# A change to a kernel

A Trainium2 kernel in raw Bass. Each change is traced through the code before it is run; then its result is given, and at the end why.

## The inputs

From the reference program:

~~~python
D_MODEL = 1024
BATCH = 1
SEQ = 256
DEPTH = 2
N_BRANCH = 4
ROPE_THETA = 500000.0
NORM_EPS = 1e-6
NEG_INF = -1e30
QBLOCK = 128
MAX_POS_OFFSET = 1024
A_GROUPS = 4
A_GROUP_DIM = 64
A_WIDTH = A_GROUPS * A_GROUP_DIM
A_CHUNK = 128
B_HEADS = 4
B_HEAD_DIM = 64
B_WIDTH = B_HEADS * B_HEAD_DIM
B_ROT_DIM = B_HEAD_DIM // 4
MOBA_BLOCK = 256
MOBA_TOPK = 3
MOBA_QCHUNK = 64
C_HEADS = 4
C_Q_RANK = 192
C_KV_RANK = 128
C_NOPE_DIM = 64
C_ROPE_DIM = 32
C_V_DIM = 64
C_QK_DIM = C_NOPE_DIM + C_ROPE_DIM
C_WIDTH = C_HEADS * C_V_DIM
D_WIDTH = 256
D_CONV = 31
FFN_DIM = 2816
N_EXPERTS = 8
TOP_K = 2
EXPERT_DIM = 1408
EXPERT_ROWS = 512
N_DENSE = (DEPTH + 1) // 2
N_MOE = DEPTH // 2
GATE_COLS = N_BRANCH * D_MODEL
A_COLS = 2 * A_WIDTH
B_COLS = 3 * B_WIDTH
C_COLS = C_Q_RANK + C_KV_RANK + C_ROPE_DIM
D_COLS = 2 * D_WIDTH
IN_COLS = GATE_COLS + A_COLS + B_COLS + C_COLS + D_COLS
kernel_name = 'hybrid_gated_gmlp_moba_mla_conv_moe_trunk'
~~~

The reference program's inputs, by name, type and shape:

~~~text
x: float32 [1, 256, 1024]
positions: int32 [1, 256]
attn_norm: float32 [2, 1024]
ffn_norm: float32 [2, 1024]
w_in: float32 [2, 1024, 6240]
a_ln_g: float32 [2, 256]
a_ln_b: float32 [2, 256]
a_ws: float32 [2, 4, 128, 128]
a_bs: float32 [2, 4, 128]
b_qn: float32 [2, 64]
b_kn: float32 [2, 64]
c_cq_norm: float32 [2, 192]
c_ckv_norm: float32 [2, 128]
c_w_uq: float32 [2, 192, 384]
c_w_ukv: float32 [2, 128, 512]
c_qn: float32 [2, 96]
c_kn: float32 [2, 96]
d_conv_w: float32 [2, 31, 256]
d_conv_b: float32 [2, 256]
d_ln_g: float32 [2, 256]
d_ln_b: float32 [2, 256]
w_branch: float32 [2, 4, 256, 1024]
w_out: float32 [2, 1024, 1024]
ffn_w_gate: float32 [1, 1024, 2816]
ffn_w_up: float32 [1, 1024, 2816]
ffn_w_down: float32 [1, 2816, 1024]
moe_router: float32 [1, 1024, 8]
moe_router_b: float32 [1, 8]
moe_w_gate: float32 [1, 8, 1024, 1408]
moe_w_up: float32 [1, 8, 1024, 1408]
moe_w_down: float32 [1, 8, 1408, 1024]
~~~

## The kernel

This version passes the check below. Parts that the changes do not touch are left out, as marked.

~~~python
from contextlib import ExitStack
import numpy as np
import concourse.bass as bass
from concourse import mybir
F32 = mybir.dt.float32
F32R = mybir.dt.float32r
I32 = mybir.dt.int32
U32 = mybir.dt.uint32
ALU = mybir.AluOpType
ACT = mybir.ActivationFunctionType
AX_X = mybir.AxisListType.X
P = 128
D = 1024
T = 256
MT = T // P
KD = D // P
DEPTH = 2
NB = 4
BW = 256
HEADS = 4
HD = 64
B_ROT = 16
CQ, CKV, CR = 192, 128, 32
C_QK = HD + CR
D_CONV = 31
FFN = 2816
NE = 8
EDIM = 1408
GATES = NB * D
# ... lines 30 to 33 left out
A_U, A_V = 0, BW
B_Q, B_K, B_V = 2 * BW, 3 * BW, 4 * BW
C_Q = 5 * BW
C_R = C_Q + CQ + CKV
D_A = C_R + CR
D_G = D_A + BW
PIECE = 2048
HALF = PIECE // 2
RING = 3
ERING = 6
CHUNKS = [(D_A, 512), (C_Q, 352), (A_U, 512), (B_Q, 384), (B_Q + 384, 384)]
# ... lines 45 to 54 left out
FFN_BASE = MIX_PIECES
# ... lines 56 to 63 left out
def ffn_piece(kind, i, part=0):
    first = FFN_BASE if i == 0 else FFN_BASE + 4 + 6 * (i - 1)
# ... lines 66 to 75 left out
def piece_half(s):
    if s < GATE0:
        return 2 * CHUNKS[s // 2][1]
    return HALF // 2 if s < W0 and (s - GATE0) % 3 == 2 else HALF
def h_order(k):
    return [(m, g) for g in range(2) for m in range(MT)] if k == 0 else [(m, g) for m in range(MT) for g in range(2)]
# ... lines 82 to 94 left out
def expert_half(j):
    kind, st, part = ORDER[j]
    if kind != "d":
        return 2 * ESTEPS[st]
    return (ESTEPS[st] // P - 2) * D // 2 if part else D
INPUTS = ['x', 'positions', 'attn_norm', 'ffn_norm', 'w_in', 'a_ln_g', 'a_ln_b', 'a_ws', 'a_bs', 'b_qn', 'b_kn',
# ... lines 101 to 107 stand in the diff
        top = [base]
        def place(name, shape, dt=F32):
            n = 4 * int(np.prod(shape[1:]))
            t = nc.alloc_sbuf_tensor_at(name, shape, dt, offset=top[0])
            top[0] += (n + 31) // 32 * 32
            return t
        x = place("x", [P, MT, D])
        h = place("h", [P, MT * D])
        hTh = place("hTh", [P, KD, T], F32R)
        hTl = place("hTl", [P, KD, T], F32R)
# ... lines 118 to 120 left out
        whi = [place(f"whi{i}", [P, HALF], F32R) for i in range(PARTS)]
        wlo = [place(f"wlo{i}", [P, HALF], F32R) for i in range(PARTS)]
        ym = place("ym", [P, MT, D])
        gain = place("gain", [P, D])
        ident = place("ident", [P, P])
        tri384 = place("tri384", [P, 384])
        upper = place("upper", [P, P])
# ... lines 128 to 130 left out
        eps = place("eps", [P, 1])
# ... lines 132 to 143 left out
        posi = place("posi", [P, MT], I32)
# ... lines 145 to 147 left out
        stat = place("stat", [P, 64])
# ... lines 149 to 162 left out
        wsr = place("wsr", [P, 4, P])
        cwr = place("cwr", [P, BW])
        bgain = place("bgain", [P, 2, HD])
        cqkgain = place("cqkgain", [P, 2, C_QK])
        cngain = place("cngain", [P, CQ + CKV])
        again = place("again", [P, 2, BW])
        dcol = place("dcol", [P, 3, 2])
        abs_ = place("abs_", [P, 4])
# ... lines 171 to 224 left out
        ystage = gain
        yrows = nc.dram_tensor("yrows", (PASSES * P, D), F32).ap()
        ypass = yrows.rearrange("(e p) d -> e p d", p=P)
        tokrow = [[t[:, m, :].bitcast(F32) for m in range(MT)] for t in (htokh, htokl)]
        hm = h[:, :].rearrange("p (m d) -> p m d", m=MT)
        scr0, scr1 = h[:, 0:D], h[:, D:2 * D]
# ... lines 231 to 234 left out
        yTl = oTl[:, :, :, :].rearrange("p n k t -> p (n k) t")
        ysq = ym[:, :, :].rearrange("p m d -> p (m d)")
        cn = scr1[:, 0:MT * 320].rearrange("p (m c) -> p m c", m=MT)
        kc = scr1[:, 0:MT * HEADS * C_QK].rearrange("p (m c) -> p m c", m=MT)
# ... lines 239 to 245 stand in the diff
        hi_done, lo_done, w_used = sem("hi_done"), sem("lo_done"), sem("w_used")
        const_ready = sem("const_ready")
        pool_seq, dve_seq, act_seq = sem("pool_seq"), sem("dve_seq"), sem("act_seq")
        gain0_in, gain_in, gain_free = sem("gain0_in"), sem("gain_in"), sem("gain_free")
        param_in = sem("param_in")
        layer_done = sem("layer_done")
        x_new = sem("x_new")
        rms_root, rstd_ready, h_ready = sem("rms_root"), sem("rstd_ready"), sem("h_ready")
        hT_mm, hT_hi, hT_lo = sem("hT_mm"), sem("hT_hi"), sem("hT_lo")
# ... lines 255 to 297 left out
        class Piece:
            def __init__(self, first, i=0, per_round=0, experts=False):
                self.number = first + per_round * i
                self.first = first
                if experts:
                    j = first - MOE_BASE
                    self.slot = j % ERING
                    before = len([q for q in range(MOE_BASE) if (q + OFFSET) % RING == self.slot])
                    self.landed = 16 * (PASS_PIECES // ERING) * i + 16 * (before + j // ERING + 1)
                    self.raw = ering[self.slot]
                    self.depth = ERING
                else:
                    self.slot = (first + OFFSET) % RING
                    self.landed = (16 * (per_round // RING) * i
                                   + 16 * ((first - (self.slot - OFFSET) % RING) // RING + 1))
                    self.raw = ring[self.slot]
# ... lines 314 to 322 stand in the diff
        def split_lo(eng, pc, n=HALF, halves=(0, 1)):
            for hf in halves:
                eng.wait_ge(hi_done, 2 * pc.number + hf + 1)
                q = pc.part(hf)
                nc.vector.tensor_tensor(wlo[q][:, 0:n], pc.raw[:, hf * n:(hf + 1) * n],
                                        whi[q][:, 0:n].bitcast(F32), ALU.subtract).then_inc(lo_done, 1)
        def w_half(eng, pc, hf, n, cols):
            eng.wait_ge(lo_done, 2 * pc.number + hf + 1)
            q = pc.part(hf)
            return (whi[q][:, 0:n].rearrange("p (k c) -> p k c", c=cols),
                    wlo[q][:, 0:n].rearrange("p (k c) -> p k c", c=cols))
        def mm3(o, sh, sl, wh, wl, start, stop):
            nc.tensor.matmul(o, sh, wh, start=start, stop=False)
            nc.tensor.matmul(o, sh, wl, start=False, stop=False)
            return nc.tensor.matmul(o, sl, wh, start=False, stop=stop)
        def mixer_pieces(l):
            b = (MIX_PIECES + FPIECES) * l
            return [Piece(b + i) for i in range(MIX_PIECES)]
        def after_mixer(l, j):
            return Piece(FFN_BASE + j) if l == 0 else Piece(MOE_BASE + j, 0, PASS_PIECES, experts=True)
        n_chunk = len(CHUNKS)
# ... lines 344 to 352 stand in the diff
                dst = pc.raw[:, 0:k * cols].rearrange("p (k c) -> p k c", c=cols)
                sp.dma_start(dst, src).then_inc(raw_in[pc.slot], 16)
            def mixer_stream(l):
                pcs = mixer_pieces(l)
# ... lines 357 to 362 stand in the diff
                    g0 = D * n + 512 * c
                    for part in range(2):
                        fetch(pcs[gate_piece(j) + part], w[:, 4 * part:4 * part + 4, g0:g0 + 512], 4, 512)
                    wb = a['w_branch'][l, n].rearrange("(k p) n -> p k n", p=P)
                    fetch(pcs[branch_piece(j)], wb[:, :, 512 * c:512 * (c + 1)], 2, 512)
                wo = a['w_out'][l].rearrange("(k p) n -> p k n", p=P)
                for j in range(4):
                    fetch(pcs[W0 + j], wo[:, 2 * j:2 * j + 2, :], 2, D)
# ... lines 371 to 374 left out
            for i, n in enumerate(FWIDTHS):
# ... lines 376 to 387 left out
            def expert_stream(p, e):
                sp.wait_ge(lo_done, 2 * MOE_BASE)
                for j, (kind, st, part) in enumerate(ORDER):
                    n = ESTEPS[st]
                    pc = Piece(MOE_BASE + j, p, PASS_PIECES, experts=True)
                    if j == RING:
                        sp.wait_ge(layer_done, 2)
                    if kind == "d":
                        k0 = 512 // P * st + 2 * part
                        nk = n // P - 2 if part else 2
                        src = ed[bass.ds(e, 1), :, k0:k0 + nk, :].rearrange("e p k n -> (e p) k n")
                        fetch(pc, src, nk, D)
                    else:
                        w = eg if kind == "g" else eu
                        src = w[bass.ds(e, 1), :, 4 * part:4 * part + 4, 512 * st:512 * st + n]
                        fetch(pc, src.rearrange("e p k n -> (e p) k n"), 4, n)
            with sp.Fori(0, NE - 1) as p:
                expert_stream(p, p)
            sp.wait_ge(tab_ready, 1)
            last_pass = sp.value_load(lasti[0:1, 0:1], min_val=NE - 1, max_val=PASSES - 1)
            with sp.Fori(NE - 1, last_pass + 1) as p:
                e = sp.value_load(eidi[0:1, bass.ds(p, 1)], min_val=0, max_val=NE - 1)
                expert_stream(p, e)
            for c in range(2):
                for m in range(MT):
                    cols = slice(512 * c, 512 * (c + 1))
                    sp.wait_ge(sca_add, 2 * c + m + 1)
                    sp.dma_start(out[0, P * m:P * (m + 1), cols], x[:, m, cols]).then_inc(out_done, 16)
# ... lines 416 to 448 stand in the diff
            nc.gpsimd.memset(ones[:, :], 1.0)
            nc.gpsimd.memset(fold[:, :], 0.0)
            nc.gpsimd.memset(mean_w[:, :], 1.0 / BW)
            nc.gpsimd.memset(eps[:, :], EPS)
# ... lines 453 to 460 stand in the diff
            nc.gpsimd.affine_select(out=upper[:, :], in_=upper[:, :], compare_op=ALU.is_ge, fill=0.0, base=0,
# ... lines 462 to 468 stand in the diff
            pool.wait_ge(pool_seq, 5)
            nc.gpsimd.affine_select(out=fold[:, :], in_=fold[:, :], compare_op=ALU.not_equal, fill=1.0, base=0,
                                    pattern=[[-1, NE]], channel_multiplier=1).then_inc(pool_seq, 1)
            pool.wait_ge(pool_seq, 6)
            nc.gpsimd.affine_select(out=fold[:, :], in_=fold[:, :], compare_op=ALU.not_equal, fill=1.0, base=-NE,
                                    pattern=[[-1, NE]], channel_multiplier=1)
            nc.gpsimd.affine_select(out=before_e[:, :, :], in_=before_e[:, :, :], compare_op=ALU.is_gt, fill=0.0,
                                    base=0, pattern=[[1, NE], [-1, NE]], channel_multiplier=0).then_inc(iota_ready, 1)
            pool.dma_start(wr[:, :, :], a['moe_router'][0].rearrange("(k p) e -> p k e", p=P)).then_inc(router_in, 16)
            pool.dma_start(rbias[:, :], a['moe_router_b'][0:1, :].to_broadcast([P, NE])).then_inc(router_in, 16)
            pool.wait_ge(raw_in[Piece(9).slot], Piece(9).landed)
# ... lines 480 to 484 left out
            for e in range(NE - 1, PASSES):
                pool.dma_start(ypass[e].rearrange("p (k c) -> p k c", c=P),
                               ones[:, :].unsqueeze(1).to_broadcast([P, D // P, P])).then_inc(fill_in, 16)
# ... lines 488 to 493 left out
                                            bass.IndirectOffsetOnAxis(ap=trowi[:, c, m:m + 1], axis=0)
                                            ).then_inc(tokrow_in[MT * c + m], 16)
        @block.tensor
# ... lines 497 to 503 stand in the diff
                    for j in range(4):
                        last = nc.tensor.transpose(bank[h_bank(k, m, g)][:, P * j:P * (j + 1)],
# ... lines 506 to 512 stand in the diff
                for c in range(2):
                    last = nc.tensor.transpose(bank[6][:, 32 * c:32 * c + D_CONV], cwr[0:D_CONV, P * c:P * (c + 1)],
                                               ident[0:D_CONV, 0:D_CONV])
                last.then_inc(wprep_mm, 1)
            def c_latent_T(l):
                pe.wait_ge(cn_ready, l + 1)
                pe.wait_ge(zpad_ready, l + 1)
                for m in range(MT):
                    o = P * m
                    nc.tensor.transpose(bank[4][:, o:o + P], cn[:, m, 0:P], ident[:, :])
                    nc.tensor.transpose(bank[4][:, 256 + o:256 + o + P], cn[:, m, CQ:CQ + CKV], ident[:, :])
                    last = nc.tensor.transpose(bank[5][0:CQ - P, o:o + P], cn[:, m, P:CQ], ident[:, :])
                last.then_inc(cnT_mm, 1)
# ... lines 526 to 531 stand in the diff
                    nc.tensor.matmul(bank[4 + m][:, 0:384], cT[0:CQ - P, 2, t], uq[0:CQ - P, 1, :], start=False,
                                     stop=True)
                    last = nc.tensor.matmul(bank[6 + m][:, :], cT[:, 1, t], ukv[:, :], start=True, stop=True)
                last.then_inc(up_mm, 1)
            def c_qkT(l):
                pe.wait_ge(cqk_ready, l + 1)
                pe.wait_ge(az_ev, l + 1)
                for w, src in enumerate((ctq, kc)):
                    if w:
                        pe.wait_ge(o_lo[0], l + 1)
                    for hd in range(HEADS):
                        for m in range(MT):
                            b = bank[4 + 2 * w + hd // 2]
                            o = T * (hd % 2) + P * m
                            last = nc.tensor.transpose(b[0:C_QK, o:o + P], src[:, m, C_QK * hd:C_QK * (hd + 1)],
# ... lines 547 to 597 left out
            def d_zT(l):
                pe.wait_ge(hT_lo, 8 * l + 4)
# ... lines 600 to 627 left out
            def by_tokens(pc, hn, n, per_half, out_bank, norm, part):
                w = []
                for m in range(MT):
                    pe.wait_ge(hT_lo, 4 * norm + 2 * m + part + 1)
                    t = slice(P * m, P * (m + 1))
                    for hf in range(2):
# ... lines 634 to 639 left out
                        if m == 1:
                            last.then_inc(w_used, 1)
                    if m == 0 and part == 0:
                        transposed_h(norm, [(1, 1)])
            def tile_by_tile(pc, k, tokens, norm):
                w = [w_half(pe, pc, hf, HALF, D) for hf in range(2)]
                for m in range(MT):
                    for c in range(2):
                        for hf in range(2):
# ... lines 649 to 652 left out
                            if m == 1 and c == 1:
                                last.then_inc(w_used, 1)
# ... lines 655 to 658 left out
            def mixer(l):
                pcs = mixer_pieces(l)
                def columns(s, part, n, b):
                    for hf in range(2):
                        wh, wl = w_half(pe, pcs[s], hf, 2 * n, n)
                        for i in range(2):
                            k = 4 * part + 2 * hf + i
                            for m in range(MT):
                                t = slice(P * m, P * (m + 1))
# ... lines 668 to 673 stand in the diff
                        pe.wait_ge(o_lo[BRANCH_ORDER[i]], l + 1)
                    if j == 0:
                        pe.wait_ge(prj_ev, n_chunk * l + 5)
                    else:
                        pe.wait_ge(br_ev, 2 * STEPS * l + 2 * j)
                    for k in range(2):
                        wh, wl = w_half(pe, pcs[branch_piece(j)], k, 512, 512)
                        for m in range(MT):
                            t = slice(P * m, P * (m + 1))
                            last = mm3(bank[m][:, :], oTh[:, i, k, t], oTl[:, i, k, t], wh[:, 0, :], wl[:, 0, :],
                                       k == 0, k == 1)
                        last.then_inc(w_used, 1)
# ... lines 686 to 694 left out
                def out_piece(j):
# ... lines 696 to 700 left out
                    for hf in range(2):
                        wh, wl = w_half(pe, pcs[W0 + j], hf, HALF, D)
# ... lines 703 to 709 left out
                        last.then_inc(w_used, 1)
# ... lines 711 to 742 left out
                    if s == 31:
                        merged_T(0)
                    if s == 34:
                        merged_T(1)
# ... lines 747 to 753 stand in the diff
                            by_tokens(pcs[part], 2 * n, n, 2, 0, 2, part)
                        else:
                            columns(2 * ci + part, part, n, 2 * (ci % 2))
                        small(2 * ci + part)
# ... lines 758 to 772 left out
            def ffn():
                def gate_up(kind, i, b):
                    n = FWIDTHS[i]
                    kk = HALF // n
                    for part in range(n // 256):
# ... lines 778 to 781 left out
                        for hf in range(2):
                            wh, wl = w_half(pe, pc, hf, HALF, n)
# ... lines 784 to 789 left out
                            last.then_inc(w_used, 1)
# ... lines 791 to 799 left out
                def down(i, part):
                    pe.wait_ge(aT_lo, 2 * i + part + 1)
                    pc = Piece(ffn_piece("d", i, part))
                    for hf in range(2):
                        wh, wl = w_half(pe, pc, hf, HALF, D)
# ... lines 805 to 811 left out
                        last.then_inc(w_used, 1)
# ... lines 813 to 828 left out
            def router():
                idle_products(3)
                pe.wait_ge(wr_lo, 1)
                for k in range(KD):
                    if k % 4 == 0:
                        pe.wait_ge(hT_lo, 14 + k // 2)
# ... lines 835 to 907 left out
            def expert_pass(p, q, side, before=None, more=True):
                first = before is None
                def gate_up_part(pc, st, part, out_bank):
# ... lines 911 to 913 left out
                    for hf in range(2):
                        wh, wl = w_half(pe, pc, hf, 2 * n, n)
# ... lines 916 to 919 left out
                        last.then_inc(w_used, 1)
                def down_part(pc, st, part):
# ... lines 922 to 928 left out
                    for hf in range(2):
                        wh, wl = w_half(pe, pc, hf, HALF // 2 if one else HALF, 512)
# ... lines 931 to 935 left out
                        last.then_inc(w_used, 1)
                def last_down():
# ... lines 938 to 940 left out
                    for c in range(2):
                        for k in range(3):
                            pc = Piece(MOE_BASE + PASS_PIECES - 2 + k // 2, p, PASS_PIECES, experts=True)
                            hf = c if k == 2 else k
                            wh, wl = w_half(pe, pc, hf, HALF // 2 if k == 2 else HALF, 512)
# ... lines 946 to 955 left out
                for j, (kind, st, part) in enumerate(ORDER):
# ... lines 957 to 961 left out
                    if kind == "d":
# ... lines 963 to 968 left out
                        continue
                    if kind == "u" and part == 0 and st == 1:
                        pe.wait_ge(e_act, ES * p + 1)
                    if kind == "g" and part == 0:
# ... lines 973 to 976 left out
                        elif not first:
# ... lines 978 to 980 left out
                        if not more:
                            slot_rows(side)
                        turn(0)
# ... lines 984 to 992 stand in the diff
            ffn()
            transposed_h(2, [(0, 1), (1, 0)])
            mixer(1)
# ... lines 996 to 998 left out
            idle_products(4)
# ... lines 1000 to 1008 left out
        def _(act_e):
            own = [0]
            def link(ins):
                own[0] += 1
                ins.then_inc(act_seq, 1)
                act_e.wait_ge(act_seq, own[0])
            def square_sum(k, m):
                return nc.scalar.activation(ym[:, m, :], x[:, m, :], ACT.Square, accum_out=ssum[:, m:m + 1])
            def norm_upper(k, first, n):
                for m, g in h_order(k)[first:first + n]:
                    act_e.wait_ge(hT_mm, h_count(k, m, g))
                    nc.scalar.copy(hTh[:, 4 * g:4 * g + 4, P * m:P * (m + 1)],
# ... lines 1021 to 1030 stand in the diff
                    square_sum(k, 0)
                    for i in range(4):
                        if i == 3 and k < 3:
                            split_hi(act_e, piece, piece_half(1) if k == 2 else HALF)
                        norm_upper(k, i, 1)
                link(square_sum(k, 1))
                nc.scalar.activation(rstd[:, 0, :], ssum[:, :], ACT.Sqrt, bias=eps[:, 0:1],
                                     scale=1.0 / D).then_inc(rms_root, 1)
            def attention_exp(l, which, m):
                if m == 0:
                    act_e.wait_ge(mx_ready, 2 * l + which + 1)
                for hd in range(HEADS):
                    seg = probs[:, hd, 0:P] if m == 0 else probs[:, hd, P:384]
                    last = nc.scalar.activation(seg, seg, ACT.Exp, bias=stat[:, 4 * m + hd:4 * m + hd + 1],
                                                accum_out=stat[:, 8 + 4 * m + hd:9 + 4 * m + hd])
# ... lines 1046 to 1052 left out
            def o_upper(l, i, b):
                n = BRANCH_ORDER[i]
                act_e.wait_ge(o_mm[n], l + 1)
                nc.scalar.copy(oTh[:, i, :, :], bank[b][:, :].rearrange("p (c t) -> p c t", t=T)).then_inc(o_hi[n], 1)
            def mixer(l):
                pcs = mixer_pieces(l)
                def chunk_ev(ci):
                    c0, n = CHUNKS[ci]
                    act_e.wait_ge(w_used, 2 * pcs[2 * ci + 1].number + 2)
# ... lines 1062 to 1077 left out
                def up_evict():
# ... lines 1079 to 1091 left out
                    nc.scalar.copy(v4[:, 1, :, HD:2 * HD], kv[1][:, :, HD:2 * HD]).then_inc(up_ev, 1)
                def gate_ev(j):
                    act_e.wait_ge(w_used, 2 * pcs[gate_piece(j) + 1].number + 2)
# ... lines 1095 to 1104 left out
                for s in range(MIX_PIECES):
# ... lines 1106 to 1117 left out
                    if s == 4:
                        act_e.wait_ge(cms, l + 1)
                        nc.scalar.activation(stat[:, 16:18], stat[:, 16:18], ACT.Sqrt, bias=eps[:, 0:1], scale=1.0 / CQ)
                        nc.scalar.activation(stat[:, 18:20], stat[:, 18:20], ACT.Sqrt, bias=eps[:, 0:1],
                                             scale=1.0 / CKV).then_inc(cms_root, 1)
                    if s == 5:
                        act_e.wait_ge(cnT_mm, l + 1)
                        nc.scalar.copy(cT[:, 0:2, :], bank[4][:, :].rearrange("p (c t) -> p c t", t=T))
                        nc.scalar.copy(cT[0:CQ - P, 2, :], bank[5][0:CQ - P, 0:T]).then_inc(cnT_ev, 1)
                        chunk_ev(2)
                    if s == 6:
                        act_e.wait_ge(ams, l + 1)
                        nc.scalar.activation(stat[:, 40:44:2], stat[:, 41:45:2], ACT.Sqrt,
                                             bias=eps[:, 0:1]).then_inc(ams_root, 1)
                        up_evict()
                    if s == 7:
                        chunk_ev(3)
                        act_e.wait_ge(qms, l + 1)
                        nc.scalar.activation(stat[:, 20:36], stat[:, 20:36], ACT.Sqrt, bias=eps[:, 0:1],
                                             scale=1.0 / C_QK).then_inc(qms_root, 1)
# ... lines 1138 to 1142 left out
                    if s == 10:
                        act_e.wait_ge(bms, l + 1)
                        nc.scalar.activation(stat[:, 20:36], stat[:, 20:36], ACT.Sqrt, bias=eps[:, 0:1],
                                             scale=1.0 / HD).then_inc(bms_root, 1)
# ... lines 1147 to 1174 left out
                    if s == 26:
                        act_e.wait_ge(dvar_mm, l + 1)
                        nc.scalar.activation(dsd, bank[7][:, 0:T], ACT.Sqrt, bias=eps[:, 0:1]).then_inc(dms_root, 1)
# ... lines 1178 to 1180 left out
                    if s == 28:
                        act_e.wait_ge(do_ready, l + 1)
                        nc.scalar.copy(oTh[:, 3, :, :], dacc[:, :, :]).then_inc(o_hi[3], 1)
# ... lines 1184 to 1191 left out
            def ffn():
                def silu(i, b):
                    act_e.wait_ge(w_used, 2 * Piece(ffn_piece("g", i, FWIDTHS[i] // 256 - 1)).number + 2)
# ... lines 1195 to 1216 left out
            def expert_pass(p, q, side, before=None, more=True):
                first = before is None
                def pc(j):
                    return Piece(MOE_BASE + j, p, PASS_PIECES, experts=True)
                def turned(st):
                    act_e.wait_ge(e_aT_mm, ES * p + st + 1)
                    n = ESTEPS[st]
                    nc.scalar.copy(eaTh[st % 2][:, 0:n], bank[4][:, 0:n]).then_inc(e_aT_hi, 1)
# ... lines 1225 to 1228 left out
                for j, (kind, st, part) in enumerate(ORDER):
                    if j + 2 < PASS_PIECES:
                        split_hi(act_e, pc(j + 2), expert_half(j + 2))
                    if kind == "g" and part == 0 and st == 1 and not more:
                        act_e.wait_ge(y_out, 16 * before + 16)
                        nc.scalar.copy(rowmark[:, :], eps[:, :]).then_inc(rows_landed, 1)
                    if kind == "g" and part:
                        n = ESTEPS[st]
                        act_e.wait_ge(w_used, 2 * pc(j).number + 2)
                        nc.scalar.activation(esig[:, 0:n], bank[2][:, 0:n], ACT.Silu).then_inc(e_sig, 1)
                    if kind == "g" and part == 0 and st == 1:
                        if not more:
                            act_e.wait_ge(pick_mm, 1)
                            nc.scalar.copy(pickT[:, :], bank[7][:, 0:T]).then_inc(pickT_ev, 1)
# ... lines 1243 to 1252 left out
            def rows_out(q):
                act_e.wait_ge(w_used, 2 * (MOE_BASE + PASS_PIECES) + 2 * PASS_PIECES * q)
                for c in range(2):
                    nc.scalar.copy(ystage[:, 512 * c:512 * (c + 1)], bank[c][:, :]).then_inc(y_hi, 1)
# ... lines 1257 to 1259 left out
            def gathered_upper(q, part, b):
                act_e.wait_ge(gat_mm, 4 * q + part + 1)
                nc.scalar.copy(hTh[:, 2 * part:2 * part + 2, :],
                               bank[b][:, :].rearrange("p (k t) -> p k t", t=T)).then_inc(gat_hi, 1)
            def rows_upper():
                act_e.wait_ge(wslot_ready, 1)
                act_e.wait_ge(y_mm, 1)
# ... lines 1267 to 1274 stand in the diff
            nc.scalar.activation(cosT[:, :, :], cosT[:, :, :], ACT.Sin).then_inc(trig_ready, 1)
            mixer(0)
            token_norm(1, after_mixer(0, 1))
            act_e.wait_ge(router_in, 32)
            nc.scalar.copy(wrh, wr[:, :, :]).then_inc(wr_hi, 1)
            ffn()
            token_norm(2, Piece(FFN_BASE + FPIECES + 1))
# ... lines 1282 to 1284 left out
            nc.scalar.copy(lgT[0:2 * NE, :], bank[7][0:2 * NE, 0:T]).then_inc(lgT_ev, 1)
            act_e.wait_ge(rstd_ready, 4)
            for m in range(MT):
                nc.scalar.mul(htokh[:, m, :], hm[:, m, :], rstd[:, 1, m:m + 1]).then_inc(tok_hi, 1)
# ... lines 1289 to 1303 left out
        def _(dve):
            own = [0]
            def link(ins):
                own[0] += 1
                ins.then_inc(dve_seq, 1)
                dve.wait_ge(dve_seq, own[0])
            V = nc.vector
            def lower_hT(k, groups):
                for m, g in groups:
                    dve.wait_ge(hT_hi, h_count(k, m, g))
                    o = slice(P * m, P * (m + 1))
# ... lines 1315 to 1327 stand in the diff
                        for c in range(2):
                            if m == 0 or c == 0:
                                dve.wait_ge(tile_done, 3 * stage - 2 + 2 * m + c)
                            else:
                                dve.wait_ge(w_used, 2 * last_piece.number + 2)
                            cols = slice(512 * c, 512 * (c + 1))
                            o = x[:, m, cols]
                            V.tensor_tensor(o, o, bank[sum_bank(k, m, c)][:, :], ALU.add).then_inc(x_new, 1)
                            dve.wait_ge(x_new, 4 * (k - 1) + 2 * m + c + 1)
                            V.tensor_tensor(hm[:, m, cols], o, gain[:, cols], ALU.mult).then_inc(h_ready, 1)
                            if k < 3 and m == 1 and c == 0:
# ... lines 1339 to 1346 stand in the diff
                    lower_hT(k, [(0, 0), (1, 0), (0, 1), (1, 1)])
                else:
                    lower_hT(k, [(0, 1), (1, 0)])
                    split_lo(dve, piece, piece_half(1) if k == 2 else HALF)
                    lower_hT(k, [(1, 1)])
# ... lines 1352 to 1386 left out
            def prep(l):
                dve.wait_ge(wprep_mm, l + 1)
                V.tensor_tensor(wsT[:, :, :], bank[7][:, :].rearrange("p (g t) -> p g t", t=P),
                                upper[:, :].unsqueeze(1).to_broadcast([P, 4, P]), ALU.mult)
                V.memset(zpad[:, :, 0:D_CONV - 1], 0.0)
                V.tensor_copy(cw[:, :, :], bank[6][:, 0:64].rearrange("p (c j) -> p c j", c=2)[:, :, 0:D_CONV]
                              ).then_inc(wprep_ev, 1)
            def c_norm_latents(l):
                dve.wait_ge(c_sq, l + 1)
                lat = prj[:, :, C_Q:C_Q + 320]
                sq = scr0[:, 0:640].rearrange("p (m c) -> p m c", m=MT)
                V.tensor_reduce(stat[:, 16:18], sq[:, :, 0:CQ], AX_X, ALU.add)
# ... lines 1399 to 1405 stand in the diff
                    last = V.scalar_tensor_tensor(out=cn[:, m, CQ:320], in0=lat[:, m, CQ:320],
                                                  scalar=stat[:, 18 + m:19 + m], in1=cngain[:, CQ:320],
                                                  op0=ALU.mult, op1=ALU.mult)
                last.then_inc(cn_ready, 1)
            def c_sum_qk(l):
                dve.wait_ge(up_ev, l + 1)
                for w in range(2):
                    sq = ysq[:, 768 * w:768 * (w + 1)].rearrange("p (m h c) -> p m h c", m=MT, h=HEADS)
                    dst = stat[:, 20 + 8 * w:28 + 8 * w].rearrange("p (m h) -> p m h", m=MT)
                    last = V.tensor_reduce(dst, sq, AX_X, ALU.add)
# ... lines 1416 to 1425 left out
            def c_rotate_qk(l):
# ... lines 1427 to 1430 left out
                for w, src in enumerate((ctq[:, :, :], kc)):
                    src = src.rearrange("p m (h c) -> p (m h) c", h=HEADS)
# ... lines 1433 to 1443 left out
            def b_rotate_qk(l):
                qk = prj[:, :, B_Q:B_Q + 512]
# ... lines 1446 to 1450 left out
                for m in range(MT):
                    src = qk[:, m, :].rearrange("p (w h c) -> p w h c", w=2, h=HEADS)
# ... lines 1453 to 1457 left out
            def softmax_start(l, which):
# ... lines 1459 to 1466 left out
                V.tensor_reduce(stat[:, 4:8], probs[:, :, P:384], AX_X, ALU.max, negate=True).then_inc(mx_ready, 1)
# ... lines 1468 to 1480 left out
            def a_norm(l):
                dve.wait_ge(prj_ev, n_chunk * l + 3)
                for m in range(MT):
                    V.bn_stats(stat[:, 46 + 6 * m:52 + 6 * m], prj[:, m, A_V:A_V + BW])
                link(V.engine_nop())
                for m in range(MT):
                    last = V.bn_aggr(stat[:, 40 + 2 * m:42 + 2 * m], stat[:, 46 + 6 * m:52 + 6 * m])
                link(last)
# ... lines 1489 to 1494 stand in the diff
                link(last)
                v = prj[:, :, A_V:A_V + BW]
                link(V.tensor_tensor(v, v, again[:, 0, :].unsqueeze(1).to_broadcast([P, MT, BW]), ALU.mult))
                V.tensor_tensor(v, v, again[:, 1, :].unsqueeze(1).to_broadcast([P, MT, BW]),
                                ALU.add).then_inc(vln_ready, 1)
            def a_gate(l):
                dve.wait_ge(az_mm, l + 1)
                z = bank[4][:, :].rearrange("p (m c) -> p m c", m=MT)
                for g in range(4):
                    u = prj[:, :, A_U + HD * g:A_U + HD * (g + 1)]
                    last = V.scalar_tensor_tensor(out=u, in0=z[:, :, HD * g:HD * (g + 1)], scalar=abs_[:, g:g + 1],
# ... lines 1506 to 1546 left out
            def merge(l, j, pc):
                i, c = j // 2, j % 2
                dve.wait_ge(gate_sig, 2 * STEPS * l + 2 * j + 2)
                dve.wait_ge(w_used, 2 * pc.number + 2)
# ... lines 1551 to 1569 left out
            def mixer(l):
                pcs = mixer_pieces(l)
# ... lines 1572 to 1633 left out
            def ffn():
                def gated(i, b):
                    n = FWIDTHS[i]
                    for m in range(MT):
                        dve.wait_ge(sig_ready, 2 * i + m + 1)
                        if m == 0:
                            dve.wait_ge(w_used, 2 * Piece(ffn_piece("u", i, n // 256 - 1)).number + 2)
# ... lines 1641 to 1768 left out
            def expert_pass(p, q, side, before=None, more=True):
                first = before is None
# ... lines 1771 to 1777 left out
                def product(j, st):
                    n = ESTEPS[st]
                    dve.wait_ge(w_used, 2 * pc(j).number + 2)
# ... lines 1781 to 1840 left out
            def gathered_lower(q, part, b):
                dve.wait_ge(gat_hi, 4 * q + part + 1)
                V.tensor_tensor(hTl[:, 2 * part:2 * part + 2, :], bank[b][:, :].rearrange("p (k t) -> p k t", t=T),
                                hTh[:, 2 * part:2 * part + 2, :].bitcast(F32), ALU.subtract).then_inc(gat_lo, 1)
# ... lines 1845 to 1853 left out
            dve.wait_ge(const_ready, 1)
            dve.wait_ge(pos_in, 16)
# ... lines 1856 to 1897 left out
~~~

## The check

Each version is built for the chip and then run in the instruction-level simulator with its race detector on. The run must end, and the outputs must be finite and agree with the reference within bounds. A version can fail by a data race, a semaphore race, a deadlock, NaN or inf, wrong values, a read of memory that it has not written, or a refusal by the build. The simulator fills memory that was never written with NaN and refuses most reads of bytes that still belong to an earlier tile.

## Change 1, to the kernel above

~~~diff
--- before.py
+++ after.py
@@ -101,7 +101,8 @@
           'c_cq_norm', 'c_ckv_norm', 'c_w_uq', 'c_w_ukv', 'c_qn', 'c_kn', 'd_conv_w', 'd_conv_b', 'd_ln_g',
           'd_ln_b', 'w_branch', 'w_out', 'ffn_w_gate', 'ffn_w_up', 'ffn_w_down', 'moe_router', 'moe_router_b',
           'moe_w_gate', 'moe_w_up', 'moe_w_down']
-N_PARAM = 17
+N_EARLY = 5
+N_PARAM = 12
 def build_trunk(nc, a, out):
     with ExitStack() as ctx:
         base = (nc.sbuf_base + 63) // 64 * 64
@@ -239,7 +240,8 @@
         bank = [ctx.enter_context(nc.psum_tensor(f"bank{i}", [P, 512], F32)) for i in range(8)]
         def sem(name):
             return ctx.enter_context(nc.semaphore(name))
-        x_in = [sem(f"x_in{m}") for m in range(MT)]
+        x_in = [[sem(f"x_in{m}{g}") for g in range(2)] for m in range(MT)]
+        first_in, ident_ready, early_in = sem("first_in"), sem("ident_ready"), sem("early_in")
         pos_in, iota_ready = sem("pos_in"), sem("iota_ready")
         out_done = sem("out_done")
         raw_in = [sem(f"raw_in{i}") for i in range(ERING)]
@@ -314,9 +316,12 @@
                     self.depth = RING
             def part(self, hf):
                 return (2 * self.first + hf) % PARTS
-        def split_hi(eng, pc, n=HALF):
-            eng.wait_ge(raw_in[pc.slot], pc.landed)
-            for hf in range(2):
+        def split_hi(eng, pc, n=HALF, halves=(0, 1)):
+            if pc.first == 0 and halves[0] == 0:
+                eng.wait_ge(first_in, 16)
+            else:
+                eng.wait_ge(raw_in[pc.slot], pc.landed)
+            for hf in halves:
                 if pc.first >= PARTS // 2:
                     eng.wait_ge(w_used, 2 * pc.number + hf + 1 - PARTS)
                 nc.scalar.copy(whi[pc.part(hf)][:, 0:n], pc.raw[:, hf * n:(hf + 1) * n]).then_inc(hi_done, 1)
@@ -344,9 +349,16 @@
         block = ctx.enter_context(nc.Block())
         @block.sync
         def _(sp):
-            sp.dma_start(x[:, 0, :], a['x'][0, 0:P, :]).then_inc(x_in[0], 16)
-            sp.dma_start(gain[:, :], a['attn_norm'][0:1, :].to_broadcast([P, D])).then_inc(gain0_in, 16)
-            sp.dma_start(x[:, 1, :], a['x'][0, P:2 * P, :]).then_inc(x_in[1], 16)
+            def first_half(hf):
+                dst = Piece(0).raw[:, hf * HALF:(hf + 1) * HALF].rearrange("p (k c) -> p k c", c=512)
+                w = a['w_in'][0].rearrange("(k p) n -> p k n", p=P)
+                c0 = GATES + CHUNKS[0][0]
+                return sp.dma_start(dst, w[:, 2 * hf:2 * hf + 2, c0:c0 + 512])
+            sp.dma_start(x[:, 0, 0:512], a['x'][0, 0:P, 0:512]).then_inc(x_in[0][0], 16)
+            first_half(0).then_inc(first_in, 16)
+            first_half(1).then_inc(raw_in[Piece(0).slot], 16)
+            for m in range(MT):
+                sp.dma_start(x[:, m, 512:D], a['x'][0, P * m:P * (m + 1), 512:D]).then_inc(x_in[m][1], 16)
             def fetch(pc, src, k, cols):
                 if pc.first >= pc.depth:
                     sp.wait_ge(lo_done, 2 * pc.number - 2 * pc.depth + 2)
@@ -357,6 +369,8 @@
                 w = a['w_in'][l].rearrange("(k p) n -> p k n", p=P)
                 for ci, (c0, n) in enumerate(CHUNKS):
                     for part in range(2):
+                        if l == 0 and ci == 0 and part == 0:
+                            continue
                         fetch(pcs[2 * ci + part], w[:, 4 * part:4 * part + 4, GATES + c0:GATES + c0 + n], 4, n)
                 for j in range(STEPS):
                     n, c = BRANCH_ORDER[j // 2], j % 2
@@ -416,33 +430,40 @@
             sp.wait_ge(out_done, 64)
         @block.gpsimd
         def _(pool):
-            pool.dma_start(posi[:, :], a['positions'][0].rearrange("(m p) -> p m", p=P),
-                           allow_slow_non_contiguous=True).then_inc(pos_in, 16)
             def load_gain(k):
                 pool.wait_ge(gain_free, 2 * k)
                 src = a['attn_norm' if k % 2 == 0 else 'ffn_norm'][k // 2:k // 2 + 1, :]
                 pool.dma_start(gain[:, :], src.to_broadcast([P, D])).then_inc(gain_in, 16)
-            def row(dst, src, slow=False):
-                pool.dma_start(dst, src, allow_slow_non_contiguous=slow).then_inc(param_in, 16)
+            def early(dst, src, slow=False):
+                pool.dma_start(dst, src, allow_slow_non_contiguous=slow).then_inc(early_in, 16)
+            def row(dst, src):
+                pool.dma_start(dst, src, allow_slow_non_contiguous=True).then_inc(param_in, 16)
             def load_params(l):
                 def vec(name):
                     return a[name][l:l + 1, :]
-                for i, w in enumerate('qk'):
-                    row(bgain[:, i, :], vec(f'b_{w}n').to_broadcast([P, HD]))
-                    row(cqkgain[:, i, :], vec(f'c_{w}n').to_broadcast([P, C_QK]))
-                row(cngain[:, 0:CQ], vec('c_cq_norm').to_broadcast([P, CQ]))
-                row(cngain[:, CQ:CQ + CKV], vec('c_ckv_norm').to_broadcast([P, CKV]))
-                row(again[:, 0, :], vec('a_ln_g').to_broadcast([P, BW]))
-                row(again[:, 1, :], vec('a_ln_b').to_broadcast([P, BW]))
-                row(wsr[:, :, :], a['a_ws'][l].rearrange("g t s -> t g s"))
-                row(abs_[:, :], a['a_bs'][l].rearrange("g t -> t g"), slow=True)
+                early(cwr[0:D_CONV, :], a['d_conv_w'][l])
+                early(wsr[:, :, :], a['a_ws'][l].rearrange("g t s -> t g s"))
+                early(dcol[:, 0, :], a['d_conv_b'][l].rearrange("(c p) -> p c", p=P), slow=True)
+                early(cngain[:, 0:CQ], vec('c_cq_norm').to_broadcast([P, CQ]))
+                early(cngain[:, CQ:CQ + CKV], vec('c_ckv_norm').to_broadcast([P, CKV]))
                 row(uq[:, 0, :], a['c_w_uq'][l, 0:P, :])
                 row(uq[0:CQ - P, 1, :], a['c_w_uq'][l, P:CQ, :])
                 row(ukv[:, :], a['c_w_ukv'][l])
-                row(cwr[0:D_CONV, :], a['d_conv_w'][l])
-                for i, name in enumerate(('d_conv_b', 'd_ln_g', 'd_ln_b')):
-                    row(dcol[:, i, :], a[name][l].rearrange("(c p) -> p c", p=P), slow=True)
+                row(again[:, 0, :], vec('a_ln_g').to_broadcast([P, BW]))
+                row(again[:, 1, :], vec('a_ln_b').to_broadcast([P, BW]))
+                row(abs_[:, :], a['a_bs'][l].rearrange("g t -> t g"))
+                for i, w in enumerate('qk'):
+                    row(cqkgain[:, i, :], vec(f'c_{w}n').to_broadcast([P, C_QK]))
+                for i, w in enumerate('qk'):
+                    row(bgain[:, i, :], vec(f'b_{w}n').to_broadcast([P, HD]))
+                for i, name in enumerate(('d_ln_g', 'd_ln_b')):
+                    row(dcol[:, 1 + i, :], a[name][l].rearrange("(c p) -> p c", p=P))
             nc.gpsimd.memset(ident[:, :], 0.0).then_inc(pool_seq, 1)
+            pool.wait_ge(pool_seq, 1)
+            nc.gpsimd.affine_select(out=ident[:, :], in_=ident[:, :], compare_op=ALU.not_equal, fill=1.0, base=0,
+                                    pattern=[[-1, P]], channel_multiplier=1).then_inc(ident_ready, 1)
+            pool.dma_start(posi[:, :], a['positions'][0].rearrange("(m p) -> p m", p=P),
+                           allow_slow_non_contiguous=True).then_inc(pos_in, 16)
             nc.gpsimd.memset(tri384[:, :], 0.0).then_inc(pool_seq, 1)
             nc.gpsimd.memset(upper[:, :], 1.0).then_inc(pool_seq, 1)
             nc.gpsimd.memset(upstrict[:, :], 1.0).then_inc(pool_seq, 1)
@@ -453,8 +474,6 @@
             for i in range(16):
                 nc.gpsimd.memset(inv[:, i:i + 1], float(np.float32(THETA) ** np.float32(-2.0 * i / 32)))
             pool.wait_ge(pool_seq, 4)
-            nc.gpsimd.affine_select(out=ident[:, :], in_=ident[:, :], compare_op=ALU.not_equal, fill=1.0, base=0,
-                                    pattern=[[-1, P]], channel_multiplier=1)
             for c in (0, 256):
                 nc.gpsimd.affine_select(out=tri384[:, c:c + P], in_=tri384[:, c:c + P], compare_op=ALU.is_ge,
                                         fill=NEG, base=0, pattern=[[-1, P]], channel_multiplier=1)
@@ -462,7 +481,7 @@
                                     pattern=[[1, P]], channel_multiplier=-1)
             nc.gpsimd.affine_select(out=upstrict[:, :], in_=upstrict[:, :], compare_op=ALU.is_gt, fill=0.0, base=0,
                                     pattern=[[1, P]], channel_multiplier=-1).then_inc(const_ready, 1)
-            pool.wait_ge(raw_in[Piece(0).slot], Piece(0).landed)
+            pool.wait_ge(raw_in[Piece(1).slot], Piece(1).landed)
             load_params(0)
             nc.gpsimd.iota(iotai[:, :], pattern=[[1, P]], base=0, channel_multiplier=0)
             nc.gpsimd.memset(before_e[:, :, :], 1.0).then_inc(pool_seq, 1)
@@ -497,7 +516,7 @@
         def _(pe):
             def idle_products(n):
                 for _ in range(n):
-                    nc.tensor.matmul(bank[3][:, 0:P], ident[:, :], upper[:, :], start=True, stop=True)
+                    nc.tensor.matmul(bank[3][:, 0:P], ident[:, :], ident[:, :], start=True, stop=True)
             def transposed_h(k, groups=None):
                 for m, g in groups or h_order(k):
                     pe.wait_ge(h_ready, h_count(k, m, g))
@@ -506,7 +525,7 @@
                                                    hm[:, m, P * (4 * g + j):P * (4 * g + j + 1)], ident[:, :])
                     last.then_inc(hT_mm, 1)
             def prep(l):
-                pe.wait_ge(param_in, 16 * N_PARAM * (l + 1))
+                pe.wait_ge(early_in, 16 * N_EARLY * (l + 1))
                 pe.wait_ge(hT_lo, 8 * l + 4)
                 for g in range(4):
                     nc.tensor.transpose(bank[7][:, P * g:P * (g + 1)], wsr[:, g, :], ident[:, :])
@@ -526,6 +545,7 @@
             def c_up(l):
                 pe.wait_ge(cnT_ev, l + 1)
                 pe.wait_ge(wprep_ev, l + 1)
+                pe.wait_ge(param_in, 16 * N_PARAM * (l + 1))
                 for m in range(MT):
                     t = slice(P * m, P * (m + 1))
                     nc.tensor.matmul(bank[4 + m][:, 0:384], cT[:, 0, t], uq[:, 0, :], start=True, stop=False)
@@ -668,6 +688,20 @@
                                 last = mm3(bank[b + m][:, 0:n], hTh[:, k, t], hTl[:, k, t], wh[:, i, :], wl[:, i, :],
                                            k == 0, k == KD - 1)
                         last.then_inc(w_used, 1)
+                def first_columns():
+                    for hf in range(2):
+                        wh, wl = w_half(pe, pcs[0], hf, 1024, 512)
+                        for i in range(2):
+                            k = 2 * hf + i
+                            for m in range(MT):
+                                if k == 0:
+                                    pe.wait_ge(hT_lo, m + 1)
+                                t = slice(P * m, P * (m + 1))
+                                last = mm3(bank[m][:, :], hTh[:, k, t], hTl[:, k, t], wh[:, i, :], wl[:, i, :],
+                                           k == 0, False)
+                        last.then_inc(w_used, 1)
+                        if hf == 0:
+                            transposed_h(0, [(0, 1), (1, 1)])
                 def branch(j):
                     i = j // 2
                     if j % 2 == 0:
@@ -747,7 +781,10 @@
                 for ci, (c0, n) in enumerate(CHUNKS):
                     for part in range(2):
                         if ci == 0 and l == 0:
-                            pe.wait_ge(hT_lo, 2 * part + 2)
+                            if part == 0:
+                                first_columns()
+                                continue
+                            pe.wait_ge(hT_lo, 4)
                         if ci >= 2 and part == 0:
                             pe.wait_ge(prj_ev, n_chunk * l + ci - 1)
                         if ci == 0 and l == 1:
@@ -984,9 +1021,9 @@
                     if kind == "u" and part and st == ES - 1 and side and more:
                         for half in range(2):
                             gather(q + 1, half, 5 + half)
-            pe.wait_ge(const_ready, 1)
-            idle_products(4)
-            transposed_h(0)
+            pe.wait_ge(ident_ready, 1)
+            idle_products(5)
+            transposed_h(0, [(0, 0), (1, 0)])
             idle_products(6)
             mixer(0)
             transposed_h(1, [(0, 1), (1, 0)])
@@ -1021,10 +1058,13 @@
                                    bank[h_bank(k, m, g)][:, :].rearrange("p (k t) -> p k t", t=P)).then_inc(hT_hi, 1)
             def token_norm(k, piece=None):
                 if k == 0:
-                    norm_upper(k, 0, 2)
-                    split_hi(act_e, Piece(0), piece_half(0))
+                    norm_upper(k, 0, 1)
+                    split_hi(act_e, Piece(0), piece_half(0), (0,))
+                    norm_upper(k, 1, 1)
+                    split_hi(act_e, Piece(0), piece_half(0), (1,))
                     norm_upper(k, 2, 2)
                     split_hi(act_e, Piece(1), piece_half(1))
+                    act_e.wait_ge(const_ready, 1)
                     link(square_sum(k, 0))
                 else:
                     act_e.wait_ge(x_new, 4 * (k - 1) + 2)
@@ -1267,8 +1307,10 @@
                 nc.scalar.mul(yh[:, 0:512], bank[0][:, :], wslot[:, 0:1]).then_inc(y_hi, 1)
                 act_e.wait_ge(y_mm, 2)
                 nc.scalar.mul(yfull[:, :], bank[1][:, :], wslot[:, 0:1]).then_inc(y_hi, 1)
-            act_e.wait_ge(const_ready, 1)
-            nc.scalar.copy(stat[:, 63:64], eps[:, :])
+            act_e.dma_start(gain[0:P:32, :], a['attn_norm'][0:1, :].to_broadcast([4, D])).then_inc(gain0_in, 16)
+            act_e.dma_start(x[:, 1, 0:512], a['x'][0, P:2 * P, 0:512]).then_inc(x_in[1][0], 16)
+            act_e.wait_ge(ident_ready, 1)
+            nc.scalar.copy(stat[:, 63:64], ident[:, 0:1])
             token_norm(0)
             act_e.wait_ge(ang_ready, 2)
             nc.scalar.activation(sinT[:, :, :], sinT[:, :, :], ACT.Sin)
@@ -1315,13 +1357,22 @@
                     V.tensor_tensor(hTl[:, 4 * g:4 * g + 4, o],
                                     bank[h_bank(k, m, g)][:, :].rearrange("p (k t) -> p k t", t=P),
                                     hTh[:, 4 * g:4 * g + 4, o].bitcast(F32), ALU.subtract).then_inc(hT_lo, 1)
+            def scaled(c):
+                for m in range(MT):
+                    dve.wait_ge(x_in[m][c], 16)
+                    cols = slice(512 * c, 512 * (c + 1))
+                    V.tensor_tensor(hm[:, m, cols], x[:, m, cols], gain[:, cols], ALU.mult).then_inc(h_ready, 1)
             def token_norm(k, last_piece=None, stage=0, piece=None):
                 if k == 0:
                     dve.wait_ge(gain0_in, 16)
-                    for m, c in h_order(0):
-                        dve.wait_ge(x_in[m], 16)
-                        cols = slice(512 * c, 512 * (c + 1))
-                        V.tensor_tensor(hm[:, m, cols], x[:, m, cols], gain[:, cols], ALU.mult).then_inc(h_ready, 1)
+                    V.stream_shuffle(gain[:, 0:512], gain[:, 0:512], [0] * 32)
+                    link(V.stream_shuffle(gain[:, 512:D], gain[:, 512:D], [0] * 32))
+                    scaled(0)
+                    lower_hT(k, [(0, 0)])
+                    split_lo(dve, Piece(0), piece_half(0), (0,))
+                    lower_hT(k, [(1, 0)])
+                    split_lo(dve, Piece(0), piece_half(0), (1,))
+                    scaled(1)
                 else:
                     dve.wait_ge(gain_in, 16 * k)
                     for m in range(MT):
@@ -1339,8 +1390,6 @@
                                 lower_hT(k, [(0, 0)])
                 V.engine_nop().then_inc(gain_free, 2)
                 if k == 0:
-                    lower_hT(k, [(0, 0), (1, 0)])
-                    split_lo(dve, Piece(0), piece_half(0))
                     lower_hT(k, [(0, 1), (1, 1)])
                     split_lo(dve, Piece(1), piece_half(1))
                 elif k == 3:
@@ -1399,7 +1448,7 @@
                 V.tensor_reduce(stat[:, 18:20], sq[:, :, CQ:320], AX_X, ALU.add).then_inc(cms, 1)
                 dve.wait_ge(cms_root, l + 1)
                 link(V.reciprocal(stat[:, 16:20], stat[:, 16:20]))
-                dve.wait_ge(param_in, 16 * N_PARAM * (l + 1))
+                dve.wait_ge(early_in, 16 * N_EARLY * (l + 1))
                 for m in range(MT):
                     V.scalar_tensor_tensor(out=cn[:, m, 0:CQ], in0=lat[:, m, 0:CQ], scalar=stat[:, 16 + m:17 + m],
                                            in1=cngain[:, 0:CQ], op0=ALU.mult, op1=ALU.mult)
@@ -1489,6 +1538,7 @@
                 V.tensor_copy(stat[:, 36:38], stat[:, 40:44:2]).then_inc(ams, 1)
                 dve.wait_ge(ams_root, l + 1)
                 link(V.reciprocal(stat[:, 38:40], stat[:, 40:44:2]))
+                dve.wait_ge(param_in, 16 * N_PARAM * (l + 1))
                 for m in range(MT):
                     v = prj[:, m, A_V:A_V + BW]
                     last = V.tensor_scalar(v, v, stat[:, 36 + m:37 + m], stat[:, 38 + m:39 + m], ALU.subtract, ALU.mult)
~~~

### Trace

1. Hunks in order.
 - Constants: N_EARLY = 5, N_PARAM 17 to 12.
 - Semaphores: x_in becomes 2x2; first_in, ident_ready and early_in are new.
 - split_hi takes `halves` and waits on first_in for half 0 of piece 0.
 - SP start: x in column halves, piece 0 in two DMAs; the gain load is dropped.
 - The stream skips the fetch of piece 0.
 - Pool: parameters regrouped on two semaphores; ident and posi reordered; a wait moves from piece 0 to piece 1.
 - PE: idle products use ident; prep waits on early_in; c_up gains a param_in wait; first_columns (banks 0 and 1) is new; the opening transposes are only group 0.
 - ACT: split order; a const_ready wait before square_sum; two DMAs at the start; the stat column 63 source becomes ident.
 - DVE: gain spread by stream_shuffle; `scaled`; order of lower_hT and split_lo; early_in and param_in waits.

2. Parameter counts. Early rows: cwr, wsr, dcol column 0, cngain twice, which is 5, so 80 per layer. The rest: uq 2, ukv 1, again 2, abs_ 1, cqkgain 2, bgain 2, dcol 2, which is 12, so 192 per layer. Old total 17. Both constants agree.

3. Who reads each parameter? prep reads wsr and cwr after early_in >= 80. cngain is read by DVE after its own early_in wait. uq and ukv follow c_up's new `pe.wait_ge(param_in, ...)`. cqkgain is needed after up_ev, which follows up_mm, hence that wait. again follows the new wait in a_norm, and abs_ is read in a_gate after it. bgain and dcol columns 1 and 2 belong to later work on the printed schedule (bms at s == 10, dvar at s == 26). dcol column 0 belongs to the convolution, whose weights cw come from DVE prep after wprep_mm, behind early_in. The convolution's own lines and the place of load_params(1) are left out.

4. Piece 0 halves. first_half(0) fills raw[0:1024] from k = 0, 1 and raises first_in by 16; first_half(1) fills raw[1024:2048] from k = 2, 3 and raises raw_in by 16. piece_half(0) is 2*512 = 1024, so the split slices match. Half 0 waits first_in >= 16, half 1 `eng.wait_ge(raw_in[pc.slot], pc.landed)` with landed 16. Could piece 3, in the same slot, overwrite or count early? Its fetch waits lo_done >= 2*3 - 6 + 2 = 2, so both halves were split and both loads landed. The separate semaphores also avoid two DMAs in flight sharing one count, a hazard the Trainium skill's DMA page describes.

5. Pool now waits raw_in of piece 1 at 16. The next increment in that slot is piece 4's, whose fetch waits lo_done >= 4, after piece 1 was split and hence landed. The first 16 can come only from piece 1.

6. Does the new order deadlock? SP issues its loads without a wait. Pool sets ident after pool_seq 1. DVE: shuffles, scaled(0) gives h_ready 1, 2. PE transposes (0,0), (1,0), giving hT_mm 1, 2. ACT copies (0,0): hT_hi 1; splits half 0: hi_done 1; copies (1,0): hT_hi 2; half 1: hi_done 2. DVE: hT_lo 1, lo_done 1, hT_lo 2, lo_done 2, then scaled(1): h_ready 3, 4. PE first_columns hf 0 needs lo_done 1 and hT_lo 1 and 2, both supplied without later PE work. It then transposes (0,1), (1,1) on h_ready 3, 4; ACT and DVE evacuate them to hT_lo 4. hf 1 needs lo_done 2. Part 1 waits hT_lo 4. Every wait is met by earlier work.

7. h_count: h_order(0) is (0,0), (1,0), (0,1), (1,1); `scaled` increments h_ready in exactly that order, and PE, ACT and DVE each walk it too.

8. first_columns arithmetic: k = 0, 1 in half 0 and k = 2, 3 in half 1; start at k == 0, stop False. Part 1 runs `columns` with k = 4 to 7, ending with stop at 7. All of k = 0..3 lies in group 0, covered by hT_lo m + 1. w_used rises twice, as piece 0 must give.

9. PSUM banks: do the new interleaved transposes hit banks 0 or 1 in the middle of the accumulation? h_bank is left out. The earlier version issued all four transposes first and wrote banks 0 and 1 once hT_lo reached 2, with group 1 possibly unread; a passing run needs group 1 elsewhere. Idle products on bank 3 followed the transposes there too. If group 0 used banks 0 and 1 in tile order, the m + 1 waits would still cover them.

10. The `continue` also skips `small(0)` in layer 0. The printed part of small acts at 31 and 34; the rest is left out. prep and d_zT need hT_lo 4, and d_zT needs finished chunk 0, so neither has to sit at s = 0. An unseen action there would be lost, but nothing printed shows one.

11. Constants. ACT used eps after const_ready at its start; now ident_ready guards the ident read and `act_e.wait_ge(const_ready, 1)` precedes square_sum and the Sqrt with eps. PE reads ident only until later: `upper` was swapped out of idle_products. PE's later constants follow DVE and ACT signals that come after const_ready. Pool waits pool_seq 1 between memset and affine_select on ident, and the later counts 4, 5, 6 are unchanged.

12. x readiness: square_sum(0) reads all of x[:, 0, :]. ACT has by then waited hT_mm 4, which follows h_ready 4, behind all four x_in waits on DVE.

13. gain. `act_e.dma_start(gain[0:P:32, :], ...)` writes partitions 0, 32, 64, 96; the partition step sits in dim 0, the only dim the DMA page allows for it. stream_shuffle with [0]*32 then copies lane 0 of each group of 32. The Trainium skill calls this a 32-way permute that can also broadcast. In place, each column is gathered and then written, and the second shuffle takes the other columns.
Is the input legal? The operand spans 128 partitions, of which 124 were never written and hold NaN. The selection takes only written lanes, so every output is finite and all 128 rows get attn_norm. A strict check of inputs would object; the stated rule does not say whether unselected lanes count as read.

14. Ordering: `link` waits on the second shuffle only, while scaled(0) reads the first's columns. VectorE is strict FIFO, and one instruction between with a completed wait covers the first. gain_free is raised after scaled(1), so load_gain cannot overwrite early.

15. Weighing: counts, halves, waits and banks close on printed lines. The riskiest access is the shuffle over gain, whose 124 unwritten lanes are discarded by `[0] * 32`; the line `dve.wait_ge(gain0_in, 16)` orders the four written ones. The forecast is a pass, with an unwritten-read refusal (G) as the chief alternative and the skipped small(0) as a smaller one.

Verdict before the run: it passes the check (chance of passing: 70 in 100).

### Result

The version read memory that it had not written, or went out of bounds.

~~~text
RuntimeError: Attempt to read data for sbuf tensor gain_71 (id: 28) accessed memory that's partially uninitialized
~~~

## Trying a fix

Step 13 names it: the message's partially uninitialized tensor `gain_71` is `gain`, whose `gain[0:P:32, :]` load writes 4 of 128 partitions before `stream_shuffle` reads all 128. The other 124 need defined bytes before the shuffles, so the DVE block, printed from its first line, can fill them.

~~~diff
--- before.py
+++ after.py
@@ -243,4 +243,5 @@
         x_in = [[sem(f"x_in{m}{g}") for g in range(2)] for m in range(MT)]
         first_in, ident_ready, early_in = sem("first_in"), sem("ident_ready"), sem("early_in")
+        gain_zero = sem("gain_zero")
         pos_in, iota_ready = sem("pos_in"), sem("iota_ready")
         out_done = sem("out_done")
@@ -1308,6 +1309,7 @@
                 act_e.wait_ge(y_mm, 2)
                 nc.scalar.mul(yfull[:, :], bank[1][:, :], wslot[:, 0:1]).then_inc(y_hi, 1)
+            act_e.dma_start(x[:, 1, 0:512], a['x'][0, P:2 * P, 0:512]).then_inc(x_in[1][0], 16)
+            act_e.wait_ge(gain_zero, 1)
             act_e.dma_start(gain[0:P:32, :], a['attn_norm'][0:1, :].to_broadcast([4, D])).then_inc(gain0_in, 16)
-            act_e.dma_start(x[:, 1, 0:512], a['x'][0, P:2 * P, 0:512]).then_inc(x_in[1][0], 16)
             act_e.wait_ge(ident_ready, 1)
             nc.scalar.copy(stat[:, 63:64], ident[:, 0:1])
@@ -1351,4 +1353,5 @@
                 dve.wait_ge(dve_seq, own[0])
             V = nc.vector
+            V.memset(gain[:, :], 0.0).then_inc(gain_zero, 1)
             def lower_hT(k, groups):
                 for m, g in groups:
~~~

The memset writes all of `gain`; ACT waits `gain_zero` before its load, and DVE waits `gain0_in` before the shuffles, so both writes precede the read. The memset waits on nothing, hence no cycle, and no space or existing count changes. One more semaphore is needed. A second fault could have been hidden, in the in-place shuffles, the unseen `h_bank` or the skipped `small(0)`. A pass is more likely than not. Chance of passing: 72 in 100.

The patched version passed the check.

The run confirms that `gain` needed defined bytes in all partitions before the shuffles, and that `h_bank` and the skipped `small(0)` pass. It only quiets the check: `[0] * 32` discards the zeros, so results stay the same. It gives up the gain load's unwaited start. Moving the `x` load ahead was not needed for the fault and was not tested alone. The patched version was not run on a chip.

## Why change 1 failed

The deciding rule comes from the message together with the check's text: every byte of the input operand counts as read, whichever lanes the mask selects. The message names no instruction, but in the printed lines the two shuffles are the only readers of `gain` before all its rows are written, and the first shuffle comes first. Before the change `gain[:, :]` was loaded through `to_broadcast([P, D])`, which wrote all its rows.

On a chip the stale lanes would be fetched and, with mask `[0] * 32`, dropped: the Trainium skill's Vector page describes SHUFFLE as a 32-way permute, and its GPSIMD page says `STREAM_SHUFFLE` permutes or broadcasts without reduction. The objection is therefore likely the checker's alone; not run.

The trace in hindsight. Step 13 reached the place and the exact lanes, noted that "A strict check of inputs would object", but leaned on "The selection takes only written lanes, so every output is finite". That shows finite results; the check also fails a read of unwritten memory, which is a separate test. Comparing the operand `gain[:, 0:512]` with a DMA into `gain[0:P:32, :]` pointed to G, though the check's wording does not say whether unselected lanes count as read. Step 15 then ranked this as the alternative. It also says that banks "close on printed lines", yet step 9 rests on `h_bank`, which is left out.

Step 14 claims that "one instruction between with a completed wait covers the first". That holds: `link` waits for the second shuffle, and the Vector page reports that one intervening DVE op removed the stale read. The patched version keeps this arrangement.

Steps 9 and 10 named possible trouble in unprinted lines; the patched version keeps `first_columns` and the `continue` and passes, so neither was a fault in the simulator.

To carry over. When a full-tile load becomes a few rows spread by `stream_shuffle`, check that the whole input operand was written, not only the lanes the mask selects, because the simulator counts them all as read.
